# Overlap rework of the norm and mixing phases: post-norm split between the scalar and vector engines, partial waits on the transposed tokens, and reordered splits, fills and window means

A Trainium2 kernel in raw Bass, reviewed for correctness before it was run.

## The reference

~~~python
import jax, jax.numpy as jnp
from jax import lax
import numpy as np
D_MODEL = 1024
BATCH = 1
SEQ = 256
DEPTH = 2
D_MIX = D_MODEL
D_POOL = D_MIX // 2
POOL_WINDOWS = (2, 4, 8, 16)
N_POOL_GROUPS = len(POOL_WINDOWS)
POOL_GROUP_DIM = D_POOL // N_POOL_GROUPS
D_ATTN = D_MIX - D_POOL
NA_HEAD_DIM = 32
NA_HEADS = D_ATTN // NA_HEAD_DIM
D_IN = D_POOL + 3 * D_ATTN
GRID_W = 64
NA_KH_MAX = 8
NA_KW = 16
D_FF = 4 * D_MODEL
N_EXPERTS = 8
TOP_K = 2
D_FF_EXPERT = (7 * D_MODEL) // 2
MOE_BLOCK = 256
RMS_EPS = 1e-6
N_DENSE = (DEPTH + 1) // 2
N_MOE = DEPTH // 2
kernel_name = 'hybrid_pool_natten_moe_encoder'
def rmsnorm(x, g):
    xf = x.astype(jnp.float32)
    y = xf * lax.rsqrt(jnp.mean(xf * xf, axis=-1, keepdims=True) + RMS_EPS)
    return (y * g.astype(jnp.float32)).astype(x.dtype)
def pool_mixer(u, pool_w, pool_scale):
    S = u.shape[1]
    uf = u.astype(jnp.float32)
    cs = jnp.concatenate([jnp.zeros_like(uf[:, :1]), jnp.cumsum(uf, axis=1)], axis=1)
    t = np.arange(S)
    outs = []
    for g, w in enumerate(POOL_WINDOWS):
        c_lo, c_hi = g * POOL_GROUP_DIM, (g + 1) * POOL_GROUP_DIM
        lo = np.clip(t - w // 2, 0, S)
        hi = np.clip(t + w - w // 2, 0, S)
        csg = cs[:, :, c_lo:c_hi]
        win_mean = (csg[:, hi] - csg[:, lo]) / (hi - lo).astype(np.float32)[None, :, None]
        delta = (win_mean - uf[:, :, c_lo:c_hi]).astype(u.dtype)
        outs.append(jnp.einsum('bsc,cd->bsd', delta, pool_w[g]))
    return jnp.concatenate(outs, axis=-1) * pool_scale
def neighbourhood_attention(q, k, v, rpb):
    B, S = q.shape[0], q.shape[1]
    rows = S // GRID_W
    kh = min(NA_KH_MAX, rows)
    qg = (q * (NA_HEAD_DIM ** -0.5)).reshape(B, rows, GRID_W, NA_HEADS, NA_HEAD_DIM)
    kg = k.reshape(B, rows, GRID_W, NA_HEADS, NA_HEAD_DIM)
    vg = v.reshape(B, rows, GRID_W, NA_HEADS, NA_HEAD_DIM)
    cols = np.arange(GRID_W)
    c0 = np.clip(cols - NA_KW // 2, 0, GRID_W - NA_KW)
    col_idx = c0[:, None] + np.arange(NA_KW)[None, :]
    dc = col_idx - cols[:, None] + (NA_KW - 1)
    def one_row(r):
        r0 = jnp.clip(r - kh // 2, 0, rows - kh)
        k_rows = lax.dynamic_slice_in_dim(kg, r0, kh, axis=1)
        v_rows = lax.dynamic_slice_in_dim(vg, r0, kh, axis=1)
        k_nb = k_rows[:, :, col_idx]
        v_nb = v_rows[:, :, col_idx]
        q_row = lax.dynamic_index_in_dim(qg, r, axis=1, keepdims=False)
        s = jnp.einsum('bchd,bicjhd->bhcij', q_row, k_nb, preferred_element_type=jnp.float32)
        dr = r0 + jnp.arange(kh) - r + (NA_KH_MAX - 1)
        bias = rpb[:, dr[:, None, None], dc[None, :, :]]
        s = s + jnp.transpose(bias, (0, 2, 1, 3)).astype(jnp.float32)[None]
        p = jax.nn.softmax(s.reshape(B, NA_HEADS, GRID_W, kh * NA_KW), axis=-1)
        p = p.reshape(B, NA_HEADS, GRID_W, kh, NA_KW).astype(v.dtype)
        return jnp.einsum('bhcij,bicjhd->bchd', p, v_nb)
    out = lax.map(one_row, jnp.arange(rows))
    return jnp.transpose(out, (1, 0, 2, 3, 4)).reshape(B, S, D_ATTN)
def swiglu(x, wg, wu, wd):
    a = jnp.einsum('bsd,df->bsf', x, wg)
    b = jnp.einsum('bsd,df->bsf', x, wu)
    return jnp.einsum('bsf,fd->bsd', jax.nn.silu(a) * b, wd)
def moe_swiglu(h, w_router, w_gate, w_up, w_down):
    B, S, D = h.shape
    T = B * S
    xt = h.reshape(T, D)
    logits = jnp.einsum('td,de->te', xt, w_router, preferred_element_type=jnp.float32)
    top_logit, top_idx = lax.top_k(logits, TOP_K)
    gates = jax.nn.softmax(top_logit, axis=-1)
    A = T * TOP_K
    e_flat = top_idx.reshape(A)
    g_flat = gates.reshape(A)
    tok_flat = jnp.repeat(jnp.arange(T, dtype=jnp.int32), TOP_K)
    order = jnp.argsort(e_flat)
    e_sorted = e_flat[order]
    counts = jnp.bincount(e_flat, length=N_EXPERTS)
    padded = (counts + MOE_BLOCK - 1) // MOE_BLOCK * MOE_BLOCK
    start = jnp.cumsum(counts) - counts
    pad_end = jnp.cumsum(padded)
    pad_start = pad_end - padded
    dest = pad_start[e_sorted] + (jnp.arange(A) - start[e_sorted])
    n_blocks = (A + MOE_BLOCK - 1) // MOE_BLOCK + N_EXPERTS
    n_rows = n_blocks * MOE_BLOCK
    row_tok = jnp.zeros((n_rows,), jnp.int32).at[dest].set(tok_flat[order])
    row_gate = jnp.zeros((n_rows,), jnp.float32).at[dest].set(g_flat[order])
    block_expert = jnp.minimum(
        jnp.searchsorted(pad_end, jnp.arange(n_blocks) * MOE_BLOCK, side='right'), N_EXPERTS - 1)
    def run_block(args):
        tok, gate, e = args
        xb = xt[tok]
        a = xb @ w_gate[e]
        b = xb @ w_up[e]
        y = (jax.nn.silu(a) * b) @ w_down[e]
        return y * gate[:, None].astype(y.dtype)
    ys = lax.map(run_block, (row_tok.reshape(n_blocks, MOE_BLOCK),
                             row_gate.reshape(n_blocks, MOE_BLOCK), block_expert))
    out = jnp.zeros((T, D), h.dtype).at[row_tok].add(ys.reshape(n_rows, D).astype(h.dtype))
    return out.reshape(B, S, D)
def setup_inputs(seed: int = 0) -> dict:
    key = jax.random.key(seed)
    ks = jax.random.split(key, 17)
    f32 = jnp.float32
    def nrm(k, shape, scale):
        return jax.random.normal(k, shape, f32) * scale
    def gain(k, shape):
        return 1.0 + 0.05 * jax.random.normal(k, shape, f32)
    return {
        'x': nrm(ks[0], (BATCH, SEQ, D_MODEL), 1.0),
        'mix_norm_pre': gain(ks[1], (DEPTH, D_MODEL)),
        'mix_norm_post': gain(ks[2], (DEPTH, D_MODEL)),
        'ffn_norm_pre': gain(ks[3], (DEPTH, D_MODEL)),
        'ffn_norm_post': gain(ks[4], (DEPTH, D_MODEL)),
        'w_in': nrm(ks[5], (DEPTH, D_MODEL, D_IN), D_MODEL ** -0.5),
        'pool_w': nrm(ks[6], (DEPTH, N_POOL_GROUPS, POOL_GROUP_DIM, POOL_GROUP_DIM), POOL_GROUP_DIM ** -0.5),
        'pool_scale': gain(ks[7], (DEPTH, D_POOL)),
        'na_rpb': nrm(ks[8], (DEPTH, NA_HEADS, 2 * NA_KH_MAX - 1, 2 * NA_KW - 1), 0.1),
        'w_out': nrm(ks[9], (DEPTH, D_MIX, D_MODEL), D_MIX ** -0.5),
        'dense_w_gate': nrm(ks[10], (N_DENSE, D_MODEL, D_FF), D_MODEL ** -0.5),
        'dense_w_up': nrm(ks[11], (N_DENSE, D_MODEL, D_FF), D_MODEL ** -0.5),
        'dense_w_down': nrm(ks[12], (N_DENSE, D_FF, D_MODEL), D_FF ** -0.5),
        'moe_router': nrm(ks[13], (N_MOE, D_MODEL, N_EXPERTS), D_MODEL ** -0.5),
        'moe_w_gate': nrm(ks[14], (N_MOE, N_EXPERTS, D_MODEL, D_FF_EXPERT), D_MODEL ** -0.5),
        'moe_w_up': nrm(ks[15], (N_MOE, N_EXPERTS, D_MODEL, D_FF_EXPERT), D_MODEL ** -0.5),
        'moe_w_down': nrm(ks[16], (N_MOE, N_EXPERTS, D_FF_EXPERT, D_MODEL), D_FF_EXPERT ** -0.5),
    }
def reference(x, mix_norm_pre, mix_norm_post, ffn_norm_pre, ffn_norm_post, w_in, pool_w,
              pool_scale, na_rpb, w_out, dense_w_gate, dense_w_up, dense_w_down,
              moe_router, moe_w_gate, moe_w_up, moe_w_down):
    B, S, _ = x.shape
    h = x
    for layer in range(DEPTH):
        hn = rmsnorm(h, mix_norm_pre[layer])
        proj = jnp.einsum('bsd,de->bse', hn, w_in[layer])
        u = proj[..., :D_POOL]
        q = proj[..., D_POOL:D_POOL + D_ATTN].reshape(B, S, NA_HEADS, NA_HEAD_DIM)
        k = proj[..., D_POOL + D_ATTN:D_POOL + 2 * D_ATTN].reshape(B, S, NA_HEADS, NA_HEAD_DIM)
        v = proj[..., D_POOL + 2 * D_ATTN:].reshape(B, S, NA_HEADS, NA_HEAD_DIM)
        y_pool = pool_mixer(u, pool_w[layer], pool_scale[layer])
        y_na = neighbourhood_attention(q, k, v, na_rpb[layer])
        mix = jnp.einsum('bse,ed->bsd', jnp.concatenate([y_pool, y_na], axis=-1), w_out[layer])
        h = h + rmsnorm(mix, mix_norm_post[layer])
        hn = rmsnorm(h, ffn_norm_pre[layer])
        j = layer // 2
        if layer % 2 == 0:
            f = swiglu(hn, dense_w_gate[j], dense_w_up[j], dense_w_down[j])
        else:
            f = moe_swiglu(hn, moe_router[j], moe_w_gate[j], moe_w_up[j], moe_w_down[j])
        h = h + rmsnorm(f, ffn_norm_post[layer])
    return h
_drawn_inputs = setup_inputs
def setup_inputs(seed=0):
    import zlib
    import numpy as np
    out = dict(_drawn_inputs(seed))
    spreads = {}
    factors = {}
    for name, (base, spread) in spreads.items():
        noise = np.random.default_rng([zlib.crc32(name.encode()), seed]).standard_normal(out[name].shape)
        drawn = base * np.exp(spread * noise) if base else spread * noise
        out[name] = __import__('jax').numpy.asarray(drawn.astype(out[name].dtype))
    for name, factor in factors.items():
        out[name] = (out[name] * factor).astype(out[name].dtype)
    return out
~~~

## The kernel before

This version passed the check below.

Parts that the change does not touch are left out, as marked.

~~~python
from contextlib import ExitStack
import concourse.bass as bass
from concourse import mybir
from concourse.alu_op_type import AluOpType as ALU
ACT = mybir.ActivationFunctionType
AX = mybir.AxisListType
F32 = mybir.dt.float32
F32R = mybir.dt.float32r
I32 = mybir.dt.int32
P = 128
D = 1024
DT = D // P
S = 256
NT = S // P
DEPTH = 2
C4 = 512
C2 = 256
HEADS = 16
HD = 32
ROWS, COLS = 4, 64
QC = 32
WIN = 40
WIN0 = 24
KWIN = 16
RPB_H, RPB_R = 15 * 31, 31
RW = 3 * RPB_H + 3 * RPB_R + (WIN - 1) + 8 + 1
MASKED = -1e30
EPS = 1e-6
POOL_PAD = 8
FE = 3584
DBLOCKS = 4096 // C4
EBLOCKS = FE // C4
NE = 8
CAP = 80
EXTRA = 2 * S // (CAP + 1)
ITEMS = NE + EXTRA
GROUPS = 8
RING = 3
STAGE = 3
MIX_LOADS = 6
DENSE_LOADS = 3 * DBLOCKS
PER_ITEM = 3 * EBLOCKS
# ... lines 43 to 49 left out
DENSE = ffn_order(DBLOCKS)
EXPERT = ffn_order(EBLOCKS)
EXPERT[-3:] = [EXPERT[-2], EXPERT[-3], EXPERT[-1]]
K_ID, K_TRI, K_ONE = 0, P, 2 * P
K_IOTA = 3 * P
K_MASK = K_IOTA + CAP
K_EDGE = K_MASK + 2 * WIN
K_LT = K_EDGE + 64
K_EPS = K_LT + 64
K_ALL = K_EPS + 1
def mixing_first_load(layer):
    return layer * (MIX_LOADS + DENSE_LOADS)
def hybrid_encoder(nc, x, mix_pre, mix_post, ffn_pre, ffn_post, w_in, pool_w, pool_scale, rpb,
                   w_out, d_gate, d_up, d_down, router, e_gate, e_up, e_down, consts, out):
    with ExitStack() as ctx:
        def sem(name):
            return ctx.enter_context(nc.semaphore(name))
# ... lines 67 to 176 left out
        pa, pb, pc, pd = (ctx.enter_context(nc.psum_tensor(n, [P, 2 * C4], F32)) for n in ("pa", "pb", "pc", "pd"))
# ... lines 178 to 258 left out
        def load_rwords(eng, layer, quarter):
            n = 4 * layer + quarter
            first = layer * HEADS * RPB_H + 4 * quarter * RPB_H + 7 * RPB_R + RPB_R // 2 - 8
            if n >= 2:
                eng.wait_ge(bias_part, 2 * (n - 1))
            for r in range(ROWS):
                src = bass.AP(rpb.tensor, first - RPB_R * r - (QC - 1), [[1, QC], [1, RW]])
                eng.dma_start(rwords[n % 2][QC * r:QC * (r + 1), :], src).then_inc(
                    rwords_landed[layer][quarter % 2], 16)
        def window_delta(eng, link, layer, g, bufs):
            w = 2 << g
            src, n = uT[:, g, :], S + 2 * POOL_PAD
# ... lines 271 to 281 left out
        MH = 2 * MOE0
        PH = 2 * PER_ITEM
        block = ctx.enter_context(nc.Block())
        @block.sync
        def _(sp):
# ... lines 287 to 315 left out
            def load_item(i, expert):
                views = {n: w[0, bass.ds(expert, 1)].rearrange("e (t p) n -> p (e t) n", p=P)
                         for n, w in (("gate", e_gate), ("up", e_up), ("down", e_down))}
                for j, (what, b) in enumerate(EXPERT):
                    src = views[what]
                    src = src[:, 4 * b:4 * b + 4, :] if what == "down" else src[:, :, b * C4:(b + 1) * C4]
                    n = 4 if what == "down" else DT
                    sp.wait_ge(split_ready, i * PH + MH + 2 * (j - RING) + 2)
                    sp.dma_start(ring[:, (MOE0 + j) % RING, :].rearrange("p (t n) -> p t n", t=n), src).then_inc(
                        w_landed[(MOE0 + j) % RING], 16)
# ... lines 326 to 333 left out
            for t in range(NT):
                sp.wait_ge(h_ready, 2 * 3 + t + 1)
                sp.dma_start(out[0, t * P:(t + 1) * P, :], h[:, t, :]).then_inc(out_landed, 16)
            sp.wait_ge(out_landed, 16 * NT)
        @block.gpsimd
        def _(pool):
# ... lines 340 to 349 left out
            def load_gpost(n):
                src = (mix_post if n % 2 == 0 else ffn_post)[n // 2]
                if n:
                    pool.wait_ge(h_ready, 2 * n)
                pool.dma_start(gpost[:, :], src.partition_broadcast(P)).then_inc(gpost_landed, 16)
            def build_bias(layer):
                for quarter in range(4):
                    n = 4 * layer + quarter
                    pool.wait_ge(rwords_landed[layer][quarter % 2], 64 * (quarter // 2 + 1))
                    for b in range(2):
# ... lines 360 to 362 left out
                        m = mask[:, b, :].unsqueeze(1).unsqueeze(1).broadcast_to([P, 4, ROWS, WIN])
                        pool.tensor_tensor(biasv[:, 4 * quarter:4 * quarter + 4, b], words, m, ALU.add).then_inc(
                            bias_part, 1)
                    if layer and quarter < 2:
                        load_rwords(pool, layer, quarter + 2)
            def window_means(layer):
                pool.wait_ge(fill_act, 4 * layer + 4)
                for g in range(3):
                    if g == 2:
                        pool.wait_ge(fill_dve, 4 * layer + 4)
                    window_delta(pool, link, layer, g, (win_a, win_b)).then_inc(delta_ready, 1)
                    pool.wait_ge(delta_ready, 3 * layer + g + 1)
            def plan_items():
# ... lines 376 to 424 left out
            load_gpre(0)
            pool.dma_start(rows[:, :], pool_scale.rearrange("l (t p) -> (l t) p", p=P)).then_inc(rows_landed, 16)
            link(pool.memset(uT[:, :, :], 0.0))
            for layer in range(DEPTH):
# ... lines 429 to 440 left out
                if layer == 0:
# ... lines 442 to 446 left out
                    load_gpre(3)
            pool.wait_ge(scored, GROUPS * DEPTH)
            pool.wait_ge(pmix_done, DEPTH)
            pool.memset(spread[:, :], 0.0)
            pool.memset(ynat[:, C4:2 * C4], 0.0).then_inc(ynat_act, 1)
            pool.memset(ynat[:, 0:C4], 0.0).then_inc(ynat_dve, 1)
            pool.memset(facc[:, :, :].rearrange("p t n -> p (t n)"), 0.0).then_inc(facc_done, 4)
            plan_items()
        @block.tensor
        def _(pe):
# ... lines 457 to 460 left out
                return mm(dst, still[1], moving[0], start=False, stop=stop)
            def split_half(n, item=None):
                pe.wait_ge(split_ready, n + 1 if item is None else item * PH + n + 1)
                return w_hi[:, n % STAGE, :], w_lo[:, n % STAGE, :]
            def transposes(n):
                for t in range(NT):
                    pe.wait_ge(hs_ready, 2 * n + t + 1)
                    bank = (pc, pd)[t]
                    for dt in range(DT):
                        ins = pe.transpose(bank[:, dt * P:(dt + 1) * P], hs[:, t, dt * P:(dt + 1) * P], ident)
                        if dt % 4 == 3:
                            ins.then_inc(hs_tp, 1)
                pe.wait_ge(hT_ready, 4 * (n + 1))
            def mixing(layer):
                h0 = 2 * mixing_first_load(layer)
                def fill(f, part):
                    if part == 0 and f >= 2:
                        pe.wait_ge((fill_act, fill_dve)[f % 2], 4 * layer + f // 2)
                    parts = [w.rearrange("p (t n) -> p t n", t=DT) for w in split_half(h0 + f)]
                    dst = pc[:, (f % 2) * C4 + part * C2:(f % 2) * C4 + (part + 1) * C2]
                    for dt in range(DT):
                        tok = (hT_hi[:, dt, :], hT_lo[:, dt, :])
                        if f in (4, 5):
                            still = [a[:, part * P:(part + 1) * P] for a in tok]
                            moving = [w[:, dt, :] for w in parts]
                        else:
                            still = [w[:, dt, part * P:(part + 1) * P] for w in parts]
                            moving = tok
                        ins = product(dst, still, moving, dt == 0, dt == DT - 1)
                    if part == 1:
                        ins.then_inc(half_done, 1)
                def scores(g):
                    b, rho = g // 4, g % 4
                    if g == 0:
                        pe.wait_ge(fill_act, 4 * layer + 2)
                        pe.wait_ge(fill_dve, 4 * layer + 2)
                    else:
                        pe.wait_ge(scored, GROUPS * layer + g)
# ... lines 499 to 515 left out
                def values(g):
# ... lines 517 to 519 left out
                    if g == 0:
                        pe.wait_ge(fill_act, 4 * layer + 3)
                        pe.wait_ge(fill_dve, 4 * layer + 3)
                    for m in range(4):
                        c = (4 * m + rho) * HD
# ... lines 525 to 528 left out
                def project(half, src):
# ... lines 530 to 536 left out
                                          half == 0 and et == 0, half == 3 and et == 1)
                        return ins
                    if half < 3:
                        for et in range(2):
                            for t in range(NT):
                                ins = products(et, t)
                    else:
                        products(0, 0)
                        products(1, 0).then_inc(tile0_done, 1)
                        products(0, 1)
                        ins = products(1, 1)
                    ins.then_inc(half_done, 1)
                for f in range(4):
                    fill(f, 0)
                    fill(f, 1)
                if layer == 0:
                    pe.wait_ge(rows_landed, 16)
                    pe.transpose(pb[:, 0:8], rows[:, :], ident[0:8, 0:8]).then_inc(cols_tp, 1)
                    pe.wait_ge(cols_ready, 1)
                for g in range(GROUPS):
                    scores(g)
                    if g:
                        turn(g - 1)
                    fill(4 + g // 2, g % 2)
                    if g == 4:
                        values(0)
                        values(1)
                    elif g == 5:
                        values(2)
                        values(3)
                    elif g > 5:
# ... lines 568 to 574 left out
                pe.wait_ge(fill_act, 4 * layer + 4)
                pe.wait_ge(fill_dve, 4 * layer + 4)
                pe.wait_ge(delta_ready, 3 * (layer + 1))
                pe.wait_ge(delta_dve_ready, layer + 1)
                for g in range(4):
                    ins = mm(pc[:, g * S:(g + 1) * S], poolw[:, g, :], delta[:, g, :], start=True, stop=True)
# ... lines 581 to 585 left out
            def dense():
                h0 = 2 * MIX_LOADS
                for j, (what, b) in enumerate(DENSE):
                    for c in range(2):
                        parts = split_half(h0 + 2 * j + c)
                        if what == "down":
                            parts = [w.rearrange("p (t n) -> p t n", t=2) for w in parts]
                            pe.wait_ge(dhid_ready, 2 * b + c + 1)
                            for t in range(NT):
# ... lines 595 to 598 left out
                                                      [w[:, f, n * C4:(n + 1) * C4] for w in parts],
                                                      b == 0 and c == 0 and f == 0,
                                                      b == DBLOCKS - 1 and c == 1 and f == 1)
                                if (b, c, t) == (DBLOCKS - 1, 1, 0):
                                    ins.then_inc(tile0_done, 1)
                        else:
                            parts = [w.rearrange("p (t n) -> p t n", t=DT) for w in parts]
                            if b:
                                pe.wait_ge(dsilu_ready if what == "gate" else dprod_ready, 2 * (b - 1) + c + 1)
                            bank = (pc if what == "gate" else pd)[:, c * C4:(c + 1) * C4]
                            for f in range(2):
                                for dt in range(DT):
                                    ins = product(bank[:, f * S:(f + 1) * S], [w[:, dt, f * P:(f + 1) * P] for w in parts],
                                                  (hT_hi[:, dt, :], hT_lo[:, dt, :]), dt == 0, dt == DT - 1)
                        ins.then_inc(half_done, 1)
            def routing():
                pe.wait_ge(router_ready, 1)
                for dt in range(DT):
                    for w in (router_hi, router_lo):
                        for part in (hT_hi, hT_lo):
                            ins = mm(pb[0:NE, 0:S], w[:, dt, :], part[:, dt, :], start=dt == 0 and w is router_hi
                                     and part is hT_hi, stop=dt == DT - 1 and w is router_lo and part is hT_lo)
                ins.then_inc(logits_done, 1)
                pe.wait_ge(lgT_ready, 1)
                for t in range(NT):
                    ins = pe.transpose(pa[:, t * NE:(t + 1) * NE], lgT[:, t * P:(t + 1) * P], ident[0:NE, 0:NE])
                ins.then_inc(logits_tp, 1)
                pe.wait_ge(sel_ready, 1)
                sel = rt[:, 16:32].rearrange("p (t e) -> p t e", t=NT)
                mm(pb[:, C4:C4 + NE], tri, sel[:, 0], start=True, stop=True)
                mm(pb[:, C4 + NE:C4 + 2 * NE], ones, sel[:, 0], start=True, stop=False)
                mm(pb[:, C4 + NE:C4 + 2 * NE], tri, sel[:, 1], start=False, stop=True)
                mm(pb[:, C4 + 2 * NE:C4 + 3 * NE], ones, sel[:, 0], start=True, stop=False)
                mm(pb[:, C4 + 2 * NE:C4 + 3 * NE], ones, sel[:, 1], start=False, stop=True).then_inc(count_done, 1)
            def gather(i):
                pe.wait_ge(pick_ready, i + 1)
                pe.wait_ge(facc_done, i * 4 + 4)
                for j in range(2):
                    for t in range(NT):
# ... lines 638 to 647 left out
            def combine(i, t):
# ... lines 649 to 651 left out
                for j in range(2):
                    pe.wait_ge(facc_done, i * 4 + 4 + 2 * t + j - 1)
                    mm(pa[:, j * C4:(j + 1) * C4], spread[0:CAP, t * P:(t + 1) * P],
                       ynat[0:CAP, j * C4:(j + 1) * C4], start=True, stop=True).then_inc(comb_done, 1)
            def expert_pass(i):
# ... lines 657 to 665 left out
                for j, (what, b) in enumerate(EXPERT):
                    for c in range(2):
# ... lines 668 to 679 left out
                        else:
                            parts = [w.rearrange("p (t n) -> p t n", t=DT) for w in parts]
                            if b and c == 0:
                                pe.wait_ge(esilu_ready if what == "gate" else ehid_ready, i * EBLOCKS + b)
                            at = (0 if what == "gate" else C4) + c * C2
                            for dt in range(DT):
                                ins = product(pc[0:CAP, at:at + C2], (xT_hi[:, dt, :], xT_lo[:, dt, :]),
                                              [w[:, dt, :] for w in parts], dt == 0, dt == DT - 1)
                        ins.then_inc(half_done, 1)
                        if what == "gate" and b and c == 0:
                            turn_hidden(b - 1)
# ... lines 691 to 724 left out
        def _(act):
            counts = {"split": 0, "squares": 0}
            def split_to(n):
                while counts["split"] < n:
                    k = counts["split"]
# ... lines 730 to 734 left out
                    if k >= STAGE:
                        act.wait_ge(half_done, k - STAGE + 1)
                    src, hi, _ = halves(seq, rows_first(seq))[c]
                    act.activation(hi, src, ACT.Copy).then_inc(hi_ready, 1)
                    counts["split"] += 1
            def rms(dst, src, c):
                counts["squares"] += 1
                s = st[:, c:c + 1]
# ... lines 743 to 745 left out
            def pre_norm(n):
                for t in range(NT):
                    if n == 0:
                        act.wait_ge(x_landed, 16)
                    else:
                        act.wait_ge(h_ready, 2 * (n - 1) + t + 1)
                    rms(hs[:, t, :], h[:, t, :], 2 * n + t).then_inc(rms_pre, 1)
                for t in range(NT):
                    for k in range(2):
                        act.wait_ge(hs_tp, 4 * n + 2 * t + k + 1)
                        act.activation(hT_hi[:, 4 * k:4 * k + 4, t * P:(t + 1) * P],
                                       (pc, pd)[t][:, k * C4:(k + 1) * C4].rearrange("p (a n) -> p a n", a=4),
                                       ACT.Copy).then_inc(hT_hi_ready, 1)
            def post_norm(n, value):
                act.preload_act_table(ACT.Sqrt)
                for t in range(NT):
                    if n == 3:
                        act.wait_ge(facc_done, value + 2 * t + 2)
                    elif t == 0:
                        act.wait_ge(tile0_done, n + 1)
                    else:
                        act.wait_ge(half_done, value)
                    src = facc[:, t, :] if n == 3 else (pa, pb)[t][:, :]
                    rms(hs[:, t, :], src, 8 + 2 * n + t).then_inc(rms_post, 1)
            def mixing(layer):
                h0 = 2 * mixing_first_load(layer)
                def fill_q():
                    act.wait_ge(half_done, h0 + 1)
                    for m in range(2):
                        dst = qT[:, m, :].rearrange("p (b r c) -> p r b c", b=2, r=ROWS)
                        ins = act.activation(dst, query_order(pc[:, m * S:(m + 1) * S]), ACT.Copy, scale=HD ** -0.5)
                    ins.then_inc(fill_act, 1)
                def fill(f, dst):
                    act.wait_ge(half_done, h0 + f + 1)
                    act.activation(dst, pc[:, 0:C4].rearrange("p (a n) -> p a n", a=2), ACT.Copy).then_inc(fill_act, 1)
                def exps(g):
# ... lines 782 to 800 left out
                for g in range(GROUPS):
                    exps(g)
                    if g:
                        probs_out(g - 1)
                    if g == 1:
                        fill(4, vv[:, :, 0:C2])
                    if g == 5:
                        fill(6, uT[:, 0:2, POOL_PAD:POOL_PAD + S])
                    if g % 2:
                        split_to(h0 + 7 + g // 2)
                probs_out(7)
                for b in range(2):
                    if b:
                        split_to(h0 + 11)
                    act.wait_ge(pv_done, GROUPS * layer + 4 * (b + 1))
                    dst = yaT_hi[:, :, :].rearrange("p e (r c) -> p (e r) c", r=ROWS)[:, :, QC * b:QC * (b + 1)]
                    act.activation(dst, token_order(pd[:, b * C4:(b + 1) * C4]), ACT.Copy).then_inc(yaT_hi_ready, 1)
                if layer:
                    act.wait_ge(router_landed, 16)
                    act.activation(router_hi[:, :, :], router_sb[:, :, :], ACT.Copy).then_inc(router_hi_ready, 1)
                else:
                    act.wait_ge(cols_ready, 1)
                act.wait_ge(pmix_done, layer + 1)
                for g in range(4):
                    c = 4 * layer + g
                    ins = act.activation(ypT_hi[:, g, :], pc[:, g * S:(g + 1) * S], ACT.Copy, scale=cols[:, c:c + 1])
                ins.then_inc(ypT_hi_ready, 1)
                split_to(h0 + 14 if layer == 0 else h0 + 12)
            def dense():
                h0 = 2 * MIX_LOADS
                for j, (what, b) in enumerate(DENSE):
                    for c in range(2):
                        k = h0 + 2 * j + c
                        split_to(k + 3)
                        if what == "gate":
                            act.wait_ge(half_done, k + 1)
                            if b:
                                act.wait_ge(dhid_ready, 2 * (b - 1) + c + 1)
# ... lines 839 to 845 left out
            def expert_split(i, k):
                seq, c = MOE0 + k // 2, k % 2
                if c == 0:
                    act.wait_ge(w_landed[seq % RING], i * (16 * PER_ITEM // RING) + 16 * (seq // RING + 1))
                act.wait_ge(half_done, i * PH + MH + k - STAGE + 1)
                src, hi, _ = halves(seq, EXPERT[k // 2][0] == "down")[c]
                act.activation(hi, src, ACT.Copy).then_inc(hi_ready, 1)
            def tokens_in(i):
                act.wait_ge(half_done, i * PH + MH - 4)
                act.wait_ge(xT_tp, i + 1)
                act.activation(xT_hi[:, :, :].rearrange("p (b t) n -> p b (t n)", b=2),
                               pa[:, :].rearrange("p (b n) -> p b n", b=2)[:, :, 0:4 * CAP], ACT.Copy).then_inc(
                    xT_hi_ready, 1)
            def tokens_gathered(i):
                act.wait_ge(gather_done, i + 1)
                act.activation(xnat[0:CAP, C4:2 * C4], pa[0:CAP, C4:2 * C4], ACT.Copy).then_inc(xnat_act, 1)
            def expert_pass(i, first, last):
                ahead = [first]
# ... lines 864 to 874 left out
                for j, (what, b) in enumerate(EXPERT):
                    for c in range(2):
# ... lines 877 to 882 left out
                        if what == "gate" and c == 1:
                            act.wait_ge(half_done, i * PH + MH + k + 1)
                            if b:
                                act.wait_ge(eT_tp, i * EBLOCKS + b)
                            act.activation(ehid[0:CAP, :], pc[0:CAP, 0:C4], ACT.Silu).then_inc(esilu_ready, 1)
                        if (what, b, c) == ("up", 0, 1):
                            act.wait_ge(spread_tp, i + 1)
                            act.activation(spread[0:CAP, :], pb[0:CAP, C4:C4 + S], ACT.Copy).then_inc(spread_ready, 1)
                        if (what, b, c) == ("down", 2, 1):
                            tokens_gathered(i + 1)
                        if (what, b, c) == ("up", EBLOCKS - 1, 1):
                            tokens_in(i + 1)
                act.wait_ge(half_done, i * PH + MH + PH)
                act.activation(ynat[0:CAP, C4:2 * C4], pd[0:CAP, C4:2 * C4], ACT.Copy).then_inc(ynat_act, 1)
                split_until(PH + 3)
# ... lines 898 to 928 left out
        def _(dve):
            counts = {"step": 0, "split": 0}
            def link(ins):
                counts["step"] += 1
                ins.then_inc(dve_step, 1)
                dve.wait_ge(dve_step, counts["step"])
            def split_to(n):
                while counts["split"] < n:
                    k = counts["split"]
# ... lines 938 to 943 left out
            def pre_norm(n):
                dve.wait_ge(gpre_landed, 16 * (n + 1))
                for t in range(NT):
                    dve.wait_ge(rms_pre, 2 * n + t + 1)
                    rms_inverse(2 * n + t)
                    dve.scalar_tensor_tensor(out=hs[:, t, :], in0=h[:, t, :], scalar=st[:, 2 * n + t:2 * n + t + 1],
                                             in1=gpre[:, :], op0=ALU.mult, op1=ALU.mult).then_inc(hs_ready, 1)
                for t in range(NT):
                    for k in range(2):
                        dve.wait_ge(hT_hi_ready, 4 * n + 2 * t + k + 1)
                        part = (slice(None), slice(4 * k, 4 * k + 4), slice(t * P, (t + 1) * P))
                        dve.tensor_tensor(hT_lo[part],
                                          (pc, pd)[t][:, k * C4:(k + 1) * C4].rearrange("p (a n) -> p a n", a=4),
                                          hT_hi[part].bitcast(F32), ALU.subtract).then_inc(hT_ready, 1)
            def post_norm(n):
                dve.wait_ge(gpost_landed, 16 * (n + 1))
                for t in range(NT):
                    dve.wait_ge(rms_post, 2 * n + t + 1)
                    rms_inverse(8 + 2 * n + t)
                    src = facc[:, t, :] if n == 3 else (pa, pb)[t][:, :]
                    link(dve.scalar_tensor_tensor(out=hs[:, t, :], in0=src, scalar=st[:, 8 + 2 * n + t:9 + 2 * n + t],
                                                  in1=gpost[:, :], op0=ALU.mult, op1=ALU.mult))
                    dve.tensor_tensor(h[:, t, :], h[:, t, :], hs[:, t, :], ALU.add).then_inc(h_ready, 1)
            def mixing(layer):
                h0 = 2 * mixing_first_load(layer)
                def fill_q():
                    dve.wait_ge(half_done, h0 + 2)
                    for m in range(2, 4):
                        dst = qT[:, m, :].rearrange("p (b r c) -> p r b c", b=2, r=ROWS)
                        ins = dve.tensor_scalar(dst, query_order(pc[:, m * S:(m + 1) * S]), HD ** -0.5, None, ALU.mult)
                    ins.then_inc(fill_dve, 1)
                def fill(f, dst):
                    dve.wait_ge(half_done, h0 + f + 1)
                    dve.tensor_copy(dst, pc[:, C4:2 * C4].rearrange("p (a n) -> p a n", a=2)).then_inc(fill_dve, 1)
                def add_bias(g):
                    b, rho = g // 4, g % 4
                    if g == 0:
                        dve.wait_ge(bias_part, 8 * (layer + 1))
                    if g >= 2:
                        dve.wait_ge(tp1_done, GROUPS * layer + g - 1)
# ... lines 984 to 990 left out
                    bs = bias[:, :].rearrange("p (m r b i j) -> p m r b i j", m=4, r=4, b=2, i=ROWS)[:, :, rho, b]
                    dve.tensor_tensor(win, sc, bs, ALU.add).then_inc(scored, 1)
                    dve.wait_ge(scored, GROUPS * layer + g + 1)
                    nm = negmax[:, g % 2, :]
                    link(dve.tensor_reduce(nm, win, AX.XY, ALU.max))
                    dve.tensor_scalar(nm, nm, -1.0, None, ALU.mult).then_inc(negmax_ready, 1)
                def normalise(g):
                    win = prob[:, g % 2, :, :, WIN0 * (g // 4):WIN0 * (g // 4) + WIN]
                    r = rinv[:, g % 2, :]
                    dve.wait_ge(exp_done, GROUPS * layer + g + 1)
                    link(dve.reciprocal(r, sums[:, g % 2, :]))
                    for m in range(4):
                        ins = dve.tensor_scalar(win[:, m], win[:, m], r[:, m:m + 1], None, ALU.mult)
                    ins.then_inc(prob_ready, 1)
                def probs_out(g):
                    dve.wait_ge(tp0_done, GROUPS * layer + g + 1)
                    if g >= 4:
                        dve.wait_ge(pv_done, GROUPS * layer + g - 3)
                    dve.tensor_copy(pt(g % 4)[:, 0], pb[:, 0:C4].rearrange("p (m q) -> p m q", m=4)).then_inc(
                        pt_dve, 1)
                split_to(h0 + 4)
                fill_q()
                split_to(h0 + 6)
                fill(3, kT[:, 2:4, :])
                if layer == 0:
                    dve.wait_ge(cols_tp, 1)
                    dve.tensor_copy(cols[:, :], pb[:, 0:8]).then_inc(cols_ready, 1)
                for g in range(GROUPS):
                    add_bias(g)
                    if g:
                        probs_out(g - 1)
                    normalise(g)
                    if g == 3:
                        fill(5, vv[:, :, C2:C4])
                    if g == 7:
                        fill(7, uT[:, 2:4, POOL_PAD:POOL_PAD + S])
                    if g % 2:
                        split_to(h0 + 7 + g // 2)
                probs_out(7)
                for b in range(2):
                    if b:
                        dve.wait_ge(fill_dve, 4 * layer + 4)
                        window_delta(dve, link, layer, 3, (win_c, win_d)).then_inc(delta_dve_ready, 1)
                    dve.wait_ge(yaT_hi_ready, 2 * layer + b + 1)
                    cut = [a[:, :, :].rearrange("p e (r c) -> p (e r) c", r=ROWS)[:, :, QC * b:QC * (b + 1)]
                           for a in (yaT_lo, yaT_hi)]
                    dve.tensor_tensor(cut[0], token_order(pd[:, b * C4:(b + 1) * C4]), cut[1].bitcast(F32),
                                      ALU.subtract).then_inc(yaT_ready, 1)
                split_to(h0 + 11)
                if layer:
                    dve.wait_ge(router_hi_ready, 1)
                    dve.tensor_tensor(router_lo[:, :, :], router_sb[:, :, :], router_hi[:, :, :].bitcast(F32),
                                      ALU.subtract).then_inc(router_ready, 1)
                dve.wait_ge(ypT_hi_ready, layer + 1)
                for g in range(4):
                    c = 4 * layer + g
                    ins = dve.scalar_tensor_tensor(out=ypT_lo[:, g, :], in0=pc[:, g * S:(g + 1) * S],
                                                   scalar=cols[:, c:c + 1], in1=ypT_hi[:, g, :].bitcast(F32),
                                                   op0=ALU.mult, op1=ALU.subtract)
                ins.then_inc(ypT_ready, 1)
                split_to(h0 + 14 if layer == 0 else h0 + 12)
            def dense():
                h0 = 2 * MIX_LOADS
                for j, (what, b) in enumerate(DENSE):
                    for c in range(2):
                        k = h0 + 2 * j + c
                        split_to(k + 3)
                        if what == "up":
                            dve.wait_ge(half_done, k + 1)
                            dve.wait_ge(dsilu_ready, 2 * b + c + 1)
                            buf = dsilu[:, c, :]
                            dve.tensor_tensor(buf, buf, pd[:, c * C4:(c + 1) * C4], ALU.mult).then_inc(dprod_ready, 1)
                            dve.wait_ge(dhid_hi_ready, 2 * b + c + 1)
                            dve.tensor_tensor(dhid_lo[:, 2 * c:2 * c + 2, :], buf.rearrange("p (f n) -> p f n", f=2),
                                              dhid_hi[:, 2 * c:2 * c + 2, :].bitcast(F32), ALU.subtract).then_inc(
                                dhid_ready, 1)
            def routing():
# ... lines 1068 to 1077 left out
                dve.wait_ge(logits_done, 1)
                dve.tensor_copy(lgT[:, :], pb[0:NE, 0:S]).then_inc(lgT_ready, 1)
                dve.wait_ge(logits_tp, 1)
                link(dve.tensor_copy(lg, pa[:, 0:16]))
# ... lines 1082 to 1110 left out
            def expert_split(i, k):
                seq, c = MOE0 + k // 2, k % 2
                dve.wait_ge(hi_ready, i * PH + MH + k + 1)
                src, hi, lo = halves(seq, EXPERT[k // 2][0] == "down")[c]
                dve.tensor_tensor(lo, src, hi.bitcast(F32), ALU.subtract).then_inc(split_ready, 1)
# ... lines 1116 to 1125 left out
            def tokens_gathered(i):
                dve.wait_ge(gather_done, i + 1)
                dve.tensor_copy(xnat[0:CAP, 0:C4], pa[0:CAP, 0:C4]).then_inc(xnat_dve, 1)
            def tokens_in(i):
                dve.wait_ge(xT_hi_ready, i + 1)
# ... lines 1131 to 1134 left out
            def combined(i, t):
                for j in range(2):
                    q = facc[:, t, j * C4:(j + 1) * C4]
                    dve.wait_ge(comb_done, i * 4 + 2 * t + j + 1)
                    dve.wait_ge(facc_done, i * 4 + 2 * t + j + 1)
                    dve.tensor_tensor(q, q, pa[:, j * C4:(j + 1) * C4], ALU.add).then_inc(facc_done, 1)
            def expert_pass(i, first, last):
                ahead = [first]
# ... lines 1143 to 1154 left out
                for j, (what, b) in enumerate(EXPERT):
                    for c in range(2):
# ... lines 1157 to 1166 left out
                        if what == "up" and c == 1:
                            dve.wait_ge(half_done, i * PH + MH + k + 1)
                            dve.wait_ge(esilu_ready, i * EBLOCKS + b + 1)
                            dve.tensor_tensor(ehid[0:CAP, :], ehid[0:CAP, :], pc[0:CAP, C4:2 * C4],
                                              ALU.mult).then_inc(ehid_ready, 1)
                            if b == 0:
                                dve.wait_ge(spread_tp, i + 1)
                                make_picks(i + 1)
                        if (what, b, c) == ("down", 2, 1):
                            tokens_gathered(i + 1)
                        if (what, b, c) == ("up", EBLOCKS - 1, 1):
                            tokens_in(i + 1)
                dve.wait_ge(half_done, i * PH + MH + PH)
                dve.tensor_copy(ynat[0:CAP, 0:C4], pd[0:CAP, 0:C4]).then_inc(ynat_dve, 1)
                split_until(PH + 3)
            pre_norm(0)
            mixing(0)
            post_norm(0)
            pre_norm(1)
            dense()
            post_norm(1)
            pre_norm(2)
            mixing(1)
            post_norm(2)
            pre_norm(3)
            for k in range(2):
                expert_split(0, k)
            routing()
            expert_split(0, 2)
            tokens_gathered(0)
            tokens_in(0)
            with dve.Fori(0, NE - 1) as i:
                expert_pass(i, 3, PH + 3)
            dve.wait_ge(plan_ready, 1)
            expert_pass(NE - 1, 3, PH)
            extra = dve.value_load(plan[0:1, 7:8], min_val=0, max_val=EXTRA)
            with dve.Fori(0, EXTRA) as n:
                with dve.If(n < extra):
                    expert_pass(n + NE, 0, PH)
            for t in range(NT):
                combined(extra + NE, t)
            post_norm(3)
_INS = ['x', 'mix_norm_pre', 'mix_norm_post', 'ffn_norm_pre', 'ffn_norm_post', 'w_in', 'pool_w', 'pool_scale',
        'na_rpb', 'w_out', 'dense_w_gate', 'dense_w_up', 'dense_w_down', 'moe_router', 'moe_w_gate', 'moe_w_up',
        'moe_w_down']
def shape_constants():
    import numpy as np
    c = np.zeros((P, K_ALL), np.float32)
    p = np.arange(P)
    c[:, K_ID:K_ID + P] = np.eye(P)
    c[:, K_TRI:K_TRI + P] = p[:, None] < p[None, :]
    c[:, K_ONE:K_ONE + P] = 1
    c[:, K_IOTA:K_IOTA + CAP] = np.arange(CAP)
    for b in range(2):
# ... lines 1221 to 1233 left out
def kernel(**inputs):
# ... lines 1235 to 1239 left out
    for name in _INS:
        a = np.ascontiguousarray(inputs[name])
        arrays[f"in_{name}"] = a
        args.append(nc.dram_tensor(f"in_{name}", a.shape, mybir.dt.from_np(a.dtype), kind="ExternalInput").ap())
    consts = shape_constants()
    arrays["in_consts"] = consts
    args.append(nc.dram_tensor("in_consts", consts.shape, F32, kind="ExternalInput").ap())
    args.append(nc.dram_tensor("out", (1, S, D), F32, kind="ExternalOutput").ap())
# ... lines 1248 to 1251 left out
~~~

## The change

The change shortens the serial stretches around each normalisation. In the post-norm, the vector engine multiplies the projection by the gain while the scalar engine computes the sum of squares into a scratch buffer, and a single fused multiply-add then updates `h`. TensorE starts its first products once the first half of the transposed tokens is ready and waits for the rest only before `dt == 4`. The pool-scale transpose, the weight splits, the last fill and the vector engine's window mean are moved to positions where they delay the attention tail less.

~~~diff
--- before.py
+++ after.py
@@ -469,17 +469,19 @@
                     for dt in range(DT):
                         ins = pe.transpose(bank[:, dt * P:(dt + 1) * P], hs[:, t, dt * P:(dt + 1) * P], ident)
                         if dt % 4 == 3:
                             ins.then_inc(hs_tp, 1)
-                pe.wait_ge(hT_ready, 4 * (n + 1))
+                pe.wait_ge(hT_ready, 4 * n + 3)
             def mixing(layer):
                 h0 = 2 * mixing_first_load(layer)
                 def fill(f, part):
                     if part == 0 and f >= 2:
                         pe.wait_ge((fill_act, fill_dve)[f % 2], 4 * layer + f // 2)
                     parts = [w.rearrange("p (t n) -> p t n", t=DT) for w in split_half(h0 + f)]
                     dst = pc[:, (f % 2) * C4 + part * C2:(f % 2) * C4 + (part + 1) * C2]
                     for dt in range(DT):
+                        if (f, part, dt) == (0, 0, 4):
+                            pe.wait_ge(hT_ready, 4 * (2 * layer + 1))
                         tok = (hT_hi[:, dt, :], hT_lo[:, dt, :])
                         if f in (4, 5):
                             still = [a[:, part * P:(part + 1) * P] for a in tok]
                             moving = [w[:, dt, :] for w in parts]
@@ -545,15 +547,15 @@
                         products(1, 0).then_inc(tile0_done, 1)
                         products(0, 1)
                         ins = products(1, 1)
                     ins.then_inc(half_done, 1)
+                if layer == 0:
+                    pe.wait_ge(rows_landed, 16)
+                    pe.transpose(pb[:, 0:8], rows[:, :], ident[0:8, 0:8]).then_inc(cols_tp, 1)
                 for f in range(4):
                     fill(f, 0)
                     fill(f, 1)
-                if layer == 0:
-                    pe.wait_ge(rows_landed, 16)
-                    pe.transpose(pb[:, 0:8], rows[:, :], ident[0:8, 0:8]).then_inc(cols_tp, 1)
-                    pe.wait_ge(cols_ready, 1)
+                pe.wait_ge(cols_ready, 1)
                 for g in range(GROUPS):
                     scores(g)
                     if g:
                         turn(g - 1)
@@ -607,14 +609,18 @@
                                 pe.wait_ge(dsilu_ready if what == "gate" else dprod_ready, 2 * (b - 1) + c + 1)
                             bank = (pc if what == "gate" else pd)[:, c * C4:(c + 1) * C4]
                             for f in range(2):
                                 for dt in range(DT):
+                                    if (j, c, f, dt) == (0, 0, 0, 4):
+                                        pe.wait_ge(hT_ready, 4 * 2)
                                     ins = product(bank[:, f * S:(f + 1) * S], [w[:, dt, f * P:(f + 1) * P] for w in parts],
                                                   (hT_hi[:, dt, :], hT_lo[:, dt, :]), dt == 0, dt == DT - 1)
                         ins.then_inc(half_done, 1)
             def routing():
                 pe.wait_ge(router_ready, 1)
                 for dt in range(DT):
+                    if dt == 4:
+                        pe.wait_ge(hT_ready, 4 * 4)
                     for w in (router_hi, router_lo):
                         for part in (hT_hi, hT_lo):
                             ins = mm(pb[0:NE, 0:S], w[:, dt, :], part[:, dt, :], start=dt == 0 and w is router_hi
                                      and part is hT_hi, stop=dt == DT - 1 and w is router_lo and part is hT_lo)
@@ -764,10 +770,12 @@
                     elif t == 0:
                         act.wait_ge(tile0_done, n + 1)
                     else:
                         act.wait_ge(half_done, value)
+                    if n == 1:
+                        act.wait_ge(bias_part, 8 * DEPTH)
                     src = facc[:, t, :] if n == 3 else (pa, pb)[t][:, :]
-                    rms(hs[:, t, :], src, 8 + 2 * n + t).then_inc(rms_post, 1)
+                    rms(pt23[:, t, :], src, 8 + 2 * n + t).then_inc(rms_post, 1)
             def mixing(layer):
                 h0 = 2 * mixing_first_load(layer)
                 def fill_q():
                     act.wait_ge(half_done, h0 + 1)
@@ -809,13 +817,12 @@
                     if g % 2:
                         split_to(h0 + 7 + g // 2)
                 probs_out(7)
                 for b in range(2):
-                    if b:
-                        split_to(h0 + 11)
                     act.wait_ge(pv_done, GROUPS * layer + 4 * (b + 1))
                     dst = yaT_hi[:, :, :].rearrange("p e (r c) -> p (e r) c", r=ROWS)[:, :, QC * b:QC * (b + 1)]
                     act.activation(dst, token_order(pd[:, b * C4:(b + 1) * C4]), ACT.Copy).then_inc(yaT_hi_ready, 1)
+                split_to(h0 + 11)
                 if layer:
                     act.wait_ge(router_landed, 16)
                     act.activation(router_hi[:, :, :], router_sb[:, :, :], ACT.Copy).then_inc(router_hi_ready, 1)
                 else:
@@ -954,17 +961,23 @@
                         part = (slice(None), slice(4 * k, 4 * k + 4), slice(t * P, (t + 1) * P))
                         dve.tensor_tensor(hT_lo[part],
                                           (pc, pd)[t][:, k * C4:(k + 1) * C4].rearrange("p (a n) -> p a n", a=4),
                                           hT_hi[part].bitcast(F32), ALU.subtract).then_inc(hT_ready, 1)
-            def post_norm(n):
+            def post_norm(n, value):
                 dve.wait_ge(gpost_landed, 16 * (n + 1))
                 for t in range(NT):
+                    if n == 3:
+                        dve.wait_ge(facc_done, value + 2 * t + 2)
+                    elif t == 0:
+                        dve.wait_ge(tile0_done, n + 1)
+                    else:
+                        dve.wait_ge(half_done, value)
+                    src = facc[:, t, :] if n == 3 else (pa, pb)[t][:, :]
+                    link(dve.tensor_tensor(hs[:, t, :], src, gpost[:, :], ALU.mult))
                     dve.wait_ge(rms_post, 2 * n + t + 1)
                     rms_inverse(8 + 2 * n + t)
-                    src = facc[:, t, :] if n == 3 else (pa, pb)[t][:, :]
-                    link(dve.scalar_tensor_tensor(out=hs[:, t, :], in0=src, scalar=st[:, 8 + 2 * n + t:9 + 2 * n + t],
-                                                  in1=gpost[:, :], op0=ALU.mult, op1=ALU.mult))
-                    dve.tensor_tensor(h[:, t, :], h[:, t, :], hs[:, t, :], ALU.add).then_inc(h_ready, 1)
+                    dve.scalar_tensor_tensor(out=h[:, t, :], in0=hs[:, t, :], scalar=st[:, 8 + 2 * n + t:9 + 2 * n + t],
+                                             in1=h[:, t, :], op0=ALU.mult, op1=ALU.add).then_inc(h_ready, 1)
             def mixing(layer):
                 h0 = 2 * mixing_first_load(layer)
                 def fill_q():
                     dve.wait_ge(half_done, h0 + 2)
@@ -1007,36 +1020,37 @@
                     if g >= 4:
                         dve.wait_ge(pv_done, GROUPS * layer + g - 3)
                     dve.tensor_copy(pt(g % 4)[:, 0], pb[:, 0:C4].rearrange("p (m q) -> p m q", m=4)).then_inc(
                         pt_dve, 1)
+                split_to(h0 + 3)
+                if layer == 0:
+                    dve.wait_ge(cols_tp, 1)
+                    dve.tensor_copy(cols[:, :], pb[:, 0:8]).then_inc(cols_ready, 1)
                 split_to(h0 + 4)
                 fill_q()
                 split_to(h0 + 6)
                 fill(3, kT[:, 2:4, :])
-                if layer == 0:
-                    dve.wait_ge(cols_tp, 1)
-                    dve.tensor_copy(cols[:, :], pb[:, 0:8]).then_inc(cols_ready, 1)
                 for g in range(GROUPS):
                     add_bias(g)
                     if g:
                         probs_out(g - 1)
                     normalise(g)
                     if g == 3:
                         fill(5, vv[:, :, C2:C4])
-                    if g == 7:
-                        fill(7, uT[:, 2:4, POOL_PAD:POOL_PAD + S])
-                    if g % 2:
+                    if g % 2 and g < 7:
                         split_to(h0 + 7 + g // 2)
+                fill(7, uT[:, 2:4, POOL_PAD:POOL_PAD + S])
                 probs_out(7)
                 for b in range(2):
-                    if b:
-                        dve.wait_ge(fill_dve, 4 * layer + 4)
-                        window_delta(dve, link, layer, 3, (win_c, win_d)).then_inc(delta_dve_ready, 1)
                     dve.wait_ge(yaT_hi_ready, 2 * layer + b + 1)
                     cut = [a[:, :, :].rearrange("p e (r c) -> p (e r) c", r=ROWS)[:, :, QC * b:QC * (b + 1)]
                            for a in (yaT_lo, yaT_hi)]
                     dve.tensor_tensor(cut[0], token_order(pd[:, b * C4:(b + 1) * C4]), cut[1].bitcast(F32),
                                       ALU.subtract).then_inc(yaT_ready, 1)
+                    if b == 0:
+                        split_to(h0 + 10)
+                dve.wait_ge(fill_dve, 4 * layer + 4)
+                window_delta(dve, link, layer, 3, (win_c, win_d)).then_inc(delta_dve_ready, 1)
                 split_to(h0 + 11)
                 if layer:
                     dve.wait_ge(router_hi_ready, 1)
                     dve.tensor_tensor(router_lo[:, :, :], router_sb[:, :, :], router_hi[:, :, :].bitcast(F32),
@@ -1180,15 +1194,15 @@
                 dve.tensor_copy(ynat[0:CAP, 0:C4], pd[0:CAP, 0:C4]).then_inc(ynat_dve, 1)
                 split_until(PH + 3)
             pre_norm(0)
             mixing(0)
-            post_norm(0)
+            post_norm(0, 2 * MIX_LOADS)
             pre_norm(1)
             dense()
-            post_norm(1)
+            post_norm(1, 2 * (MIX_LOADS + DENSE_LOADS))
             pre_norm(2)
             mixing(1)
-            post_norm(2)
+            post_norm(2, MH)
             pre_norm(3)
             for k in range(2):
                 expert_split(0, k)
             routing()
@@ -1204,9 +1218,9 @@
                 with dve.If(n < extra):
                     expert_pass(n + NE, 0, PH)
             for t in range(NT):
                 combined(extra + NE, t)
-            post_norm(3)
+            post_norm(3, extra * 4 + 4 * NE + 4)
 _INS = ['x', 'mix_norm_pre', 'mix_norm_post', 'ffn_norm_pre', 'ffn_norm_post', 'w_in', 'pool_w', 'pool_scale',
         'na_rpb', 'w_out', 'dense_w_gate', 'dense_w_up', 'dense_w_down', 'moe_router', 'moe_w_gate', 'moe_w_up',
         'moe_w_down']
 def shape_constants():
~~~

## The check

The check is the build for the chip, then a run in the instruction-level simulator with its race detector on. The run must end, and the outputs must be finite and agree with the reference within bounds. The ways it can end:

A. it passes
B. a data race: two accesses to the same memory (SBUF, PSUM or DRAM) that nothing orders, a PSUM bank conflict among them
C. a semaphore race: a wait that different increments can meet, or an increment or clear that is not ordered with a wait and can change what the wait sees
D. deadlock or hang: instructions wait on each other for ever, whether the build finds the cycle, the simulator stops, or the run times out
E. NaN or inf turns up in an output or on the way
F. wrong values: finite, but they differ from the reference by more than the check allows
G. a read of memory that was never written or still holds another tile's data, or an access out of bounds
H. the build refuses the kernel: no space, an operand or instruction that the hardware rules do not allow, or a check of the builder such as low-precision accumulation
I. the chip stops the program with an error

## The review, before the run

**Partial `hT_ready` waits.** DVE increments in the order (t0,k0), (t0,k1), (t1,k0), (t1,k1).
- At `4 * n + 3`, blocks dt 0..3 are complete for both token tiles and both readers of `pc` are done.
- The outstanding read is `pd[:, C4:2*C4]`. The first products write `pc` (mixing, and dense if it starts on a gate block) or `pb` (routing), so no bank is shared.
- The completing waits are 4 and 12 for mixing, 8 for dense and 16 for routing. Each sits before dt 4 of the first product. Safe.

**Pool-scale columns.** The PE transpose into `pb[:, 0:8]` now precedes the fills.
- DVE copies it after `split_to(h0 + 3)`. Splits 0..2 need no `half_done`, so there is no cycle.
- PE still waits `cols_ready` before scores. In layer 1 that wait is already met. Safe.

**Split and fill order.**
- DVE's split h0+9 moves behind the b=0 `yaT_lo`. Fill 7 needs only h0+7, and projection half 0 needs h0+8, made at g=5.
- ACT's split h0+10 needs `half_done` h0+8, which is fill 7.
- `window_delta` still follows `fill_dve` 4·layer+4 and precedes the PE wait on `delta_dve_ready`.
- No cycle is visible.

**Post-norm counts.**
- `tile0_done` reaches 1, 2, 3. `half_done` targets are 12, 60 and MH = 72, which match 12+48+12.
- For n=3, the memset gives 4 and NE+extra+1 combines give 4 each, so `value + 2*t + 2` is exact.

**`hs` and `h`.**
- ACT's pre-norm scratch into `hs` waits `h_ready`, which follows DVE's last read of `hs`.
- DVE's early write of `hs` uses the gate ACT used before, so PE's readers are finished.
- The product into `hs` is linked before the fused update.
- The arithmetic is the same up to rounding.

**`pt23` as scratch.**
- The added `act.wait_ge(bias_part, 8 * DEPTH)` at n=1 suggests that `pt23` shares space with the words read by `build_bias`.
- At n=0, ACT's write must also precede the layer 1 `load_rwords`, whose own wait is only on `bias_part`. Its caller is not shown. A preceding `load_gpost(1)` would order it through `h_ready`; a gate on `pv_done` would not.
- The n=1 wait would deadlock if `build_bias(1)` sat behind an `h_ready` 4 wait.
- The early memsets of `spread`, `ynat` and `facc` must not overlap `pt23` at n=2.

**PSUM reads in post-norm: least trust.**
- Before, DVE read `(pa, pb)[t]` only after `dve.wait_ge(rms_post, 2 * n + t + 1)`, so ACT had finished with those banks.
- Now ACT waits `tile0_done` n+1 and runs Square over `pa[:, :]`. DVE waits the same `tile0_done` n+1 and runs `link(dve.tensor_tensor(hs[:, t, :], src, gpost[:, :], ALU.mult))` over the same `pa[:, :]`.
- The `rms_post` wait now comes after that read. For t=1 both engines may be gated by the same `half_done` value and both read `pb`.
- Both streams cover 128 partitions and the same two banks, 1024 columns each. Nothing orders them for n = 0, 1 or 2.
- The Trainium skill's "PSUM — Partial Sum Buffer" page says two engines on one bank and quadrant collide even when both only read, with wrong data and an error status.
- The visible code elsewhere keeps the rule: `fill` and the expert `tokens_gathered` split by bank, and the `yaT` and `ypT` subtractions wait for ACT's read.
- Only n=3 is harmless, since `facc` is in SBUF.

A detector that treats a bank as the shared resource should report ACT against DVE at the first post-norm. One that looks only for a write in the pair would let it through, leaving the `pt23` question.

A 0.32, B 0.55, C 0.02, D 0.05, E 0.01, F 0.02, G 0.01, H 0.01, I 0.01

Forecast: B

## The result

The version failed with a data race.

~~~text
PsumBankConflict: PSUM bank conflict (core 0): Activation READ(pa) and the earlier DVE READ(pa) both use PSUM bank 0, partitions 0-31, and nothing orders them: the earlier instruction is DVE instruction #118 and engine Activation is only synchronized with DVE instructions through #115. Two engines may not access one 2048-byte PSUM bank within the same 32-partition quadrant at the same time, reads included and whether or not their bytes overlap (here partitions 0-127 on DVE and 0-127 on Activation): the bank is one single-ported RAM per partition and the hardware does not arbitrate. On trn2 the NEFF runs to completion and NRT reports TRAINIUM_NC_ERROR_TYPE_PSUM_COLLISION (NRT_EXEC_COMPLETED_WITH_ERR, code 1004), a colliding read can return corrupted data and a colliding Activation or DVE write is mostly dropped; measured for every pairing of a PE write, an Activation read or write and a DVE read or write in one block, clean across quadrants and across banks. Order the two with a semaphore wait, or put them on different banks. (neuron-cc's scheduler fences such pairs, in a pass concourse does not run; Tile serializes the accesses to each PSUM bank.)
Prior Instruction I-8221 : DVE TensorTensor wait:S[tile0_done]>=1 out=[dt.float32@hs_53_set:[[2048, 128], [1, 1024]]] in=[dt.float32@pa_set:[[1024, 128], [1, 1024]], dt.float32@gpost_57_set:[[1024, 128], [1, 1024]]] op=AluOpType.mult  update:S[dve_step]++1
Current Instruction I-6866 : ACT Activation wait:S[tile0_done]>=1 out=[dt.float32@pt23_71_set:[[2048, 128], [1, 1024]], dt.float32@st_62_set+8:[[64, 128], [1, 1]]] in=[dt.float32@pa_set:[[1024, 128], [1, 1024]], 0, 1, 0] func=ActivationFunctionType.Square  update:S[squares]++1
~~~

## The repair

A later version passed the same check. Against the failing version:

~~~diff
--- before.py
+++ after.py
@@ -965,18 +965,20 @@
             def post_norm(n, value):
                 dve.wait_ge(gpost_landed, 16 * (n + 1))
                 for t in range(NT):
                     if n == 3:
                         dve.wait_ge(facc_done, value + 2 * t + 2)
                     elif t == 0:
                         dve.wait_ge(tile0_done, n + 1)
                     else:
                         dve.wait_ge(half_done, value)
+                    if n < 3:
+                        dve.wait_ge(squares, 4 * n + 3 + t)
                     src = facc[:, t, :] if n == 3 else (pa, pb)[t][:, :]
                     link(dve.tensor_tensor(hs[:, t, :], src, gpost[:, :], ALU.mult))
                     dve.wait_ge(rms_post, 2 * n + t + 1)
                     rms_inverse(8 + 2 * n + t)
                     dve.scalar_tensor_tensor(out=h[:, t, :], in0=hs[:, t, :], scalar=st[:, 8 + 2 * n + t:9 + 2 * n + t],
                                              in1=h[:, t, :], op0=ALU.mult, op1=ALU.add).then_inc(h_ready, 1)
             def mixing(layer):
                 h0 = 2 * mixing_first_load(layer)
                 def fill_q():
~~~

## Why

**The fault.** `post_norm` on DVE used to reach its PSUM read only after `dve.wait_ge(rms_post, 2 * n + t + 1)`. `rms_post` is raised by ACT's `rms(...)`, after the Square that reads the same source. That wait therefore did more than one job: it delivered the statistic in `st`, and it also kept DVE off `pa` and `pb` until ACT had left them.

The change moves the first PSUM read above that wait. DVE now executes `dve.wait_ge(tile0_done, n + 1)` (or `half_done` for t = 1) and then `link(dve.tensor_tensor(hs[:, t, :], src, gpost[:, :], ALU.mult))`. ACT's `post_norm` waits `tile0_done` n + 1 as well and runs its Square over the same `src`. Both waits order each engine after TensorE, and neither orders the two engines against each other.

**The message.** Both instructions carry `wait:S[tile0_done]>=1`. The wait value is n + 1, so this is n = 0, t = 0, the first post-norm. The DVE TensorTensor reads `pa` and writes `hs`. The ACT Square reads `pa` and writes `pt23`.

`pa` is `[P, 2 * C4]` in float32, which is 4096 bytes per partition, or two banks. Both reads cover all 1024 columns and 128 partitions, so they share every quadrant of both banks; the report names bank 0, partitions 0-31. The detector had ACT synchronised with DVE only through instruction #115, and the read is #118. Nobody writes the shared data here, yet the bank itself is the conflicting resource.

The same shape recurs for t = 1 on `pb` and for n = 1 and 2. The run stopped at the first pair, so those were not reported. At n = 3 `src` is `facc`, an SBUF tensor, and no bank is involved.

**The repair.** Two lines are added before the read: `if n < 3:` and `dve.wait_ge(squares, 4 * n + 3 + t)`. The tool text shows that the Square itself does `update:S[squares]++1`.

ACT runs two squares in each `pre_norm` and two in each `post_norm`, in alternation. `pre_norm(0)` makes counts 1 and 2, `post_norm(0)` makes 3 and 4, `pre_norm(1)` makes 5 and 6, and `post_norm(1)` makes 7 and 8. The Square of `post_norm(n)`, tile t, is therefore number 4n + 3 + t, exactly the awaited value. That covers 3 and 4, 7 and 8, and 11 and 12.

This is a cure. DVE's read now follows completion of ACT's read of the same tile, on both banks and for both tiles. It costs the overlap with the Square of the same tile. DVE waits for the Square alone, and the later `rms_post` wait still guards `st`, so the multiply can still run beside whatever `rms` does after the Square.

**What was not involved.** The repair touches nothing else. The partial `hT_ready` waits, the moved pool-scale transpose, the reordered splits and fills, the moved `window_delta` and the `pt23` scratch with its `bias_part` wait are all unchanged in the version that passed. The check raised nothing against them there.

**Not settled.** The body of `rms` is left out, so what ACT does between the Square and the `rms_post` increment is not visible. How much of the intended gain survives is not shown.

## On a chip

Yes, the harm would be real: the PSUM page of the Trainium skill measures ScalarE-read against VectorE-read on one bank and quadrant as a collision, with status 1004 and mostly wrong data in the colliding reads. Here both engines are released by the same semaphore value and read the same two banks, so overlap is likely, though this version was not run on a chip.

## The review in hindsight

The review named the cause and chose the right letter. The deciding step was asking what the old `rms_post` wait had ordered besides `st`: "Before, DVE read `(pa, pb)[t]` only after `dve.wait_ge(rms_post, 2 * n + t + 1)`, so ACT had finished with those banks." It then set the two gates side by side, saw the same `tile0_done` n+1 on both engines, and applied the bank rule to a pair of reads. It also correctly exempted n = 3 because `facc` is in SBUF.

Its second suspicion, `pt23`, was marked as resting on a caller not shown. The repaired version leaves that code unchanged and passes, so no race or deadlock came from it in this check.

## What to carry to other kernels

When a wait is moved below an instruction to start it earlier, list everything that wait ordered, not only the value it was named for. Two engines released by the same producer semaphore are ordered after the producer but not against each other. In PSUM that matters even for two reads: ScalarE and VectorE on one bank and 32-partition quadrant need an order between them, such as a semaphore wait, or different banks or quadrants. A count raised by the very instruction that reads the bank orders a waiter after that one read; work out its value over every earlier increment, and check separately what orders the first engine's next access to the bank.
